# A change to a kernel

A Trainium2 kernel in raw Bass. Each change is traced through the code before it is run; then its result is given, and at the end why.

## The inputs

From the reference program:

~~~python
D_MODEL = 1024
BATCH = 1
SEQ = 256
DEPTH = 2
SSD_EXPAND = 2
SSD_D_INNER = SSD_EXPAND * D_MODEL
SSD_HEAD_DIM = 64
SSD_N_HEADS = SSD_D_INNER // SSD_HEAD_DIM
SSD_N_GROUPS = 4
SSD_HEADS_PER_GROUP = SSD_N_HEADS // SSD_N_GROUPS
SSD_D_STATE = 128
SSD_CONV_WIDTH = 4
SSD_CHUNK = 128
SSD_CONV_DIM = SSD_D_INNER + 2 * SSD_N_GROUPS * SSD_D_STATE
S5_WIDTH = D_MODEL
S5_GROUP = 16
S5_N_GROUPS = S5_WIDTH // S5_GROUP
S5_STATE = 64
S5_MIN_STEP = 0.001
S5_MAX_STEP = 0.1
S5_MAX_REAL = -1e-4
FFN_HIDDEN = 2816
RMS_EPS = 1e-6
IN_PROJ_DIM = SSD_D_INNER + SSD_CONV_DIM + SSD_N_HEADS + S5_WIDTH + 2 * D_MODEL
SPLITS = list(np.cumsum([SSD_D_INNER, SSD_CONV_DIM, SSD_N_HEADS, S5_WIDTH, D_MODEL]))
HEAD_DIM = 64
MIX_HEADS = 12
MIX_WIDTH = MIX_HEADS * HEAD_DIM
MEM_HEADS = 4
MEM_WIDTH = MEM_HEADS * HEAD_DIM
MEM_LEN = 256
CONV_WIDTH = 3
ROPE_DIM = HEAD_DIM // 4
ROPE_THETA = 500000.0
MOBA_BLOCK = 256
MOBA_TOPK = 3
MOBA_Q_CHUNK = 16
D_FF = 2816
N_EXPERTS = 8
def setup_inputs(seed=0):
    out = dict(first_inputs(seed))
    for name, value in second_inputs(seed + 1).items():
        if name != "x":
            out[name + "_2"] = value
    return out
def setup_inputs(seed=0):
    import zlib
    import numpy as np
    out = dict(_drawn_inputs(seed))
    spreads = {}
    factors = {'s5_lambda_re': 200.0,
     'ffn2_post_g': 2.894,
     's5_lambda_im': 22.128,
     's5_b_re': 32.28,
     's5_b_im': 29.122,
     's5_c_re': 30.408,
     's5_c_im': 27.168,
     's5_log_step': 24.528}
    for name, (base, spread) in spreads.items():
        noise = np.random.default_rng([zlib.crc32(name.encode()), seed]).standard_normal(out[name].shape)
        drawn = base * np.exp(spread * noise) if base else spread * noise
        out[name] = jnp.asarray(drawn.astype(out[name].dtype))
    for name, factor in factors.items():
        out[name] = (out[name] * factor).astype(out[name].dtype)
    return out
~~~

## The kernel

This version passes the check below. Parts that the changes do not touch are left out, as marked.

~~~python
from collections import defaultdict
from contextlib import ExitStack, contextmanager
import numpy as np
import concourse.bass as bass
from concourse import mybir
F32 = mybir.dt.float32
F32R = mybir.dt.float32r
BF16 = mybir.dt.bfloat16
I32 = mybir.dt.int32
ALU = mybir.AluOpType
ACT = mybir.ActivationFunctionType
AX_X = mybir.AxisListType.X
MULT, ADD, SUB, MIN, MAX, EQ = ALU.mult, ALU.add, ALU.subtract, ALU.min, ALU.max, ALU.is_equal
P = 128
T = 256
D = 1024
DT = D // P
DEPTH = 2
HID = 2816
STEPS = HID // 256
# ... lines 21 to 26 left out
RING = 3
# ... lines 28 to 49 left out
B_MEM, B_INA = 0, 4
B_WO1 = B_INA + 10
B_FFN = B_WO1 + 4
B_KV = B_FFN + 3 * STEPS
B_Q = B_KV + 6
B_WO2 = B_Q + 4
# ... lines 56 to 92 left out
    put("first", (N_EXPERTS - np.arange(N_EXPERTS))[None, :])
    return c
def causal_mask():
# ... lines 96 to 102 stand in the diff
        "sum_added": 2, "picked": 1, "y_copied": 1, "scatter_ready": 1, "down_used": 11, "gathered": 1,
        "front_used": 11, "back_used": 11, "hidden_turned": 11, "scatter_turned": 1, "scattered": 1, "raw_a":
        128, "raw_b": 64, "raw_c": 128, "front_in_1": 128, "back_in_1": 128, "front_in_2": 96, "back_in_2": 96,
        "down_in_1": 64, "down_in_2": 48, "hi_ready": 33, "xh_ready": 2, "moe_silu": 11, "kh_ready": 11,
        "dve_step": 1},
    "pass": {
        "front_ready": 88, "back_ready": 88, "down_ready": 88, "x_ready": 16, "staged": 88, "hidden_ready": 88,
        "sum_added": 16, "picked": 9, "y_copied": 8, "scatter_ready": 8, "down_used": 88, "gathered": 8,
        "front_used": 88, "back_used": 88, "hidden_turned": 88, "scatter_turned": 8, "scattered": 8, "raw_a":
        1024, "raw_b": 512, "raw_c": 1024, "front_in_1": 1024, "back_in_1": 1024, "front_in_2": 768,
# ... lines 113 to 119 stand in the diff
        "group_sq": 4, "acc_read": 2, "chunk_used": 123, "prm_psum": 1, "turned": 12, "gate_a": 22, "up_a": 22,
        "s5_psum": 1, "c_psum": 8, "in_psum": 8, "local_psum": 8, "e_psum": 8, "y5_psum": 8, "dtok_psum": 1,
        "gm_psum": 4, "cum_psum": 16, "xt_psum": 8, "y_psum": 16, "group_sum": 4},
    "moe_step": {
        "staged": 1, "front_ready": 1, "back_ready": 1, "down_ready": 1, "hidden_ready": 1, "down_used": 1,
# ... lines 125 to 138 left out
    def due(self, name, n=1):
        self.seen[name] += n
        return self._value(self.seen, name)
    def one(self, name):
        self.given[name] += 1
        return 1
# ... lines 145 to 148 left out
    def last(self, name):
        return self._value(self.given, name)
    @contextmanager
    def loop(self, eng, n, where):
        before = [dict(k) for k in (self.seen, self.given)]
# ... lines 154 to 177 left out
def build(nc, a, out):
    ctx = ExitStack()
    with ctx:
# ... lines 181 to 185 left out
        H = sb("H", [P, 2, D])
# ... lines 187 to 194 left out
        G = sb("G", [P, 16, T])
        conv_in = sb("conv_in", [P, 2, 2, T + 3])
        conv_out = sb("conv_out", [P, 2, 2, T])
        gain = conv_out[:, :, :, :].rearrange("p a b n -> p (a b n)")
# ... lines 199 to 208 left out
        eps = sb("eps", [P, 5])
        sums = sb("sums", [P, 3, 2])
        zero_bf = sb("zero_bf", [1, P], BF16)
        PS = ctx.enter_context(nc.psum_tensor("PS", [P, 8, 512], F32))
# ... lines 213 to 226 left out
        weighted, scaled, unused = by_token(U5[:, :, :]), by_token(G[:, 0:8, :]), by_token(G[:, 8:16, :])
        weighted_2, unused_2 = wk(0, 2, D), wk(4096, 2, D)
        BY_TOKEN, OUT_BY_TOKEN = (PS[:, b:b + 4, :].rearrange("p (t b) n -> p t (b n)", t=2) for b in (0, 4))
# ... lines 230 to 270 left out
        ins = flat(XC[:, 8:12, :]).rearrange("p (w n) -> p w n", w=8)
# ... lines 272 to 285 left out
        gmask = wk(3072, 2, 384)
        xt = wk(3840, 2, 2 * T)
# ... lines 288 to 294 stand in the diff
                 "gm_psum gm_ready xt_psum xt_ready cum_psum decay_ready masked y_psum y_ready "
                 "group_sq group_sum group_root group_ready acc_read glu_ready "
# ... lines 297 to 300 left out
                 "act_step dve_step pool_step pool_waited sp_waited out_sent").split()
        s = {n: ctx.enter_context(nc.semaphore(n)) for n in names}
        LANDED = ("raw_a", "raw_b", "raw_c")
# ... lines 304 to 314 left out
        def _(sp):
            n = Count()
            def load(slot, src, cols=2048, alone=False):
                sp.wait_ge(s["weights_ready"], n.due("weights_ready"))
                if alone:
                    sp.sem_inc(s["sp_waited"], 1)
                sp.dma_start(raw[:, slot, 0:cols].rearrange("p (k n) -> p k n", k=src.shape[1]), src)\
# ... lines 322 to 326 left out
            def load_gain(row):
                sp.dma_start(gain, row.to_broadcast([P, D])).then_inc(s["gain_in"], 16)
            def load_shift(row):
                sp.dma_start(shift, row.to_broadcast([P, D])).then_inc(s["gain_in"], 16)
# ... lines 331 to 341 left out
            def load_gains(l):
                row = 0
                for name in ("ffn1_pre_g", "ffn1_post_g", "mix_pre_g", "mix_post_g", "ffn2_pre_g", "ffn2_post_g",
                             "ssd_norm_g", "s5_d", "ssd_conv_b"):
                    src = a[name][l].rearrange("(k p) -> k p", p=P)
                    sp.dma_start(prm_rows[row:row + src.shape[0], 0, :], src).then_inc(s["gains_in"], 16)
                    row += src.shape[0]
                sp.dma_start(prm_rows[0:96, 1, :], a["ssd_conv_w"][l].rearrange("w (k p) -> (w k) p", p=P))\
                  .then_inc(s["gains_in"], 16)
# ... lines 351 to 367 left out
            sp.dma_start(H[:, :, :], a["x"][0].rearrange("(t p) d -> p t d", p=P)).then_inc(s["x_in"], 16)
            sp.dma_start(con[:, :], a["consts"]).then_inc(s["consts_in"], 16)
            load_gains(0)
            for l in range(DEPTH):
                ffn1 = a["ffn1_w_gate"][l], a["ffn1_w_up"][l], a["ffn1_w_down"][l]
                ffn_step(*ffn1, 0)
                sp.wait_ge(s["h_ready"], n.due("h_ready", 2))
# ... lines 375 to 388 left out
                for kind, i in GLU_ORDER:
                    src = chunk_r(a["w_branch_b"][l], 256 * i) if kind == "b" else \
# ... lines 391 to 402 left out
                sp.wait_ge(s["h_ready"], n.due("h_ready", 2))
# ... lines 404 to 431 left out
            sp.wait_ge(s["h_ready"], n.due("h_ready", 2))
# ... lines 433 to 436 left out
            for i in range(6):
                if i == 3:
                    sp.wait_ge(s["h_ready"], n.due("h_ready", 2))
# ... lines 440 to 471 left out
            for kind in ("front", "back"):
                sp.wait_ge(s["weights_ready"], n.due("weights_ready"))
                load_half(kind, 0, 0, MOE_RAW[kind][0], MOE_LANDED[kind][0])
            sp.wait_ge(s["weights_ready"], n.due("weights_ready"))
# ... lines 476 to 478 left out
            sp.wait_ge(s["h_ready"], n.due("h_ready", 2))
# ... lines 480 to 494 left out
            for t in range(2):
                sp.wait_ge(s["h_ready"], n.due("h_ready"))
                sp.dma_start(out[0][t * P:(t + 1) * P, :], H[:, t, :]).then_inc(s["out_sent"], 16)
            sp.wait_ge(s["out_sent"], n.due("out_sent", 32))
        @block.tensor
        def _(pe):
# ... lines 501 to 503 left out
            def warm(bank, count):
                for _ in range(count):
                    mm(PS[:, bank, 0:256], cst("ident"), con[:, 0:256], start=True, stop=True, skip_group_check=True)
# ... lines 507 to 510 left out
            def col_tile(dst, slot, u, width=256, tokens=T, fresh=False):
                for k in range(DT):
                    if fresh and k % 2 == 0:
                        pe.wait_ge(s["x_ready"], n.due("x_ready"))
                    last = product(dst, slot, x_hi[:, k, 0:tokens], x_lo[:, k, 0:tokens], k * width + u * P, k == 0)
                return last
            def c_chunk(c, tiles=2, width=256, fresh=False):
# ... lines 518 to 522 left out
                pe.wait_ge(s["weights_ready"], n.due("weights_ready"))
                for u in range(tiles):
                    last = col_tile(PS[:, bank, u * T:(u + 1) * T], c % RING, u, width, fresh=fresh and u == 0)
                last.then_inc(s["chunk_used"], n.one("chunk_used"))
# ... lines 527 to 531 left out
            def r_tile(slot, kt, k):
                for o in range(DT):
                    last = product(ACC[:, o, :], slot, k_hi[:, k, :], k_lo[:, k, :], kt * D + o * P, False)
                return last
            def r_chunk(c, i):
                pe.wait_ge(s["weights_ready"], n.due("weights_ready"))
                for kt in range(2):
                    pe.wait_ge(s["staged"], n.due("staged"))
                    last = r_tile(c % RING, kt, (2 * i + kt) % 4)
                last.then_inc(s["chunk_used"], n.one("chunk_used"))
            def token_chunk(c, i, bank=0):
                slot = c % RING
                pe.wait_ge(s["weights_ready"], n.due("weights_ready"))
                for kt in range(2):
                    pe.wait_ge(s["staged"], n.due("staged"))
                    for t in range(2):
                        hi, lo = (x[:, (2 * i + kt) % 4, t * P:(t + 1) * P] for x in (k_hi, k_lo))
                        for left, right in ((hi, w_hi), (hi, w_lo), (lo, w_hi)):
# ... lines 550 to 555 stand in the diff
                    pe.wait_ge(s[event], n.due(event))
                    for k in range(DT):
                        last = nc.tensor.transpose(ACC[:, k, t * P:(t + 1) * P], src[:, t, k * P:(k + 1) * P], cst("ident"))
                        if t and k % 2:
                            last.then_inc(s["turned"], n.one("turned"))
# ... lines 561 to 564 left out
            def sum_features(src, bank, tiles=DT):
                for k in range(tiles):
                    last = mm(PS[:, bank, 0:T], cst("ones"), src[:, k, :], start=(k == 0), stop=(k == tiles - 1))
                return last
            def turn_row(dst, src):
                return mm(dst, src, cst("ident", 32, 0, 32), start=True, stop=True, skip_group_check=True)
# ... lines 571 to 576 left out
            def ffn(rows=False):
                def step(first=False, turned=False):
                    pe.wait_ge(s["weights_ready"], n.due("weights_ready"))
                    col_tile(PS[:, 4, 0:T], 0, 0, fresh=first).then_inc(s["gate_a"], n.one("gate_a"))
                    if first:
                        zero_acc()
                    pe.wait_ge(s["weights_ready"], n.due("weights_ready"))
                    col_tile(PS[:, 5, 0:T], 1, 0).then_inc(s["up_a"], n.one("up_a"))
                    col_tile(PS[:, 6, 0:T], 0, 1).then_inc(s["chunk_used"], n.one("chunk_used"))
                    if turned:
                        pe.wait_ge(s["s5c_ready"], n.due("s5c_ready"))
                    col_tile(PS[:, 7, 0:T], 1, 1).then_inc(s["chunk_used"], n.one("chunk_used"))
# ... lines 589 to 687 left out
            def mixer():
# ... lines 689 to 718 left out
                pe.wait_ge(s["x_ready"], n.due("x_ready", 2))
# ... lines 720 to 729 left out
                warm(6, 10)
# ... lines 731 to 733 left out
            pe.sem_inc(s["chunk_used"], RING)
            n.given["chunk_used"] += RING
            n.due("weights_ready", RING)
            pe.wait_ge(s["consts_in"], 16)
            pe.wait_ge(s["setup_done"], n.due("setup_done"))
            with n.loop(pe, DEPTH, "layer"):
                pe.wait_ge(s["gains_in"], n.due("gains_in", 16 * 10))
                for i in range(2):
                    last = nc.tensor.transpose(PS[:, 7, 96 * i:96 * i + 96], prm_rows[0:96, i, :], cst("ident", 96, 0, 96))
                last.then_inc(s["prm_psum"], n.one("prm_psum"))
# ... lines 744 to 753 stand in the diff
                for k in range(DT):
                    hi, lo = (x[:, k, t * P:(t + 1) * P] for x in (x_hi, x_lo))
                    whi, wlo = (x[:, slot, k * 256:(k + 1) * 256] for x in (w_hi, w_lo))
# ... lines 757 to 760 left out
            def v_chunk(c):
# ... lines 762 to 766 left out
                pe.wait_ge(s["weights_ready"], n.due("weights_ready"))
                for t in range(2):
                    last = row_tile(PS[:, bank, t * T:(t + 1) * T], c % RING, t)
                last.then_inc(s["chunk_used"], n.one("chunk_used"))
            def turn_tokens(src):
                for k in range(DT):
                    for t in range(2):
                        last = nc.tensor.transpose(PS[:, 4 + k // 2, (k % 2) * T + t * P:(k % 2) * T + (t + 1) * P],
                                                   src[:, t, k * P:(k + 1) * P], cst("ident"))
                    if k % 2:
                        last.then_inc(s["turned"], n.one("turned"))
            def attention(heads, wait):
# ... lines 779 to 808 left out
                for p in range(pairs):
# ... lines 810 to 813 left out
                    if p == 0:
                        warm(6, wait)
# ... lines 816 to 819 left out
            n.due("h_ready", 6 * DEPTH)
            pe.wait_ge(s["mem_in"], n.due("mem_in", 16))
            turn_tokens(x_tok)
            for l in range(2):
                c_chunk(B_MEM + 2 * l, fresh=(l == 0))
                if l:
                    pe.wait_ge(s["h_ready"], n.peek("h_ready", 2))
                    pe.wait_ge(s["params2_in"], n.due("params2_in", 16 * 4))
                    nc.tensor.transpose(PS[:, 7, 0:ROWS2], prm_rows[0:ROWS2, 0, :], cst("ident", ROWS2, 0, ROWS2))\
                      .then_inc(s["prm_psum"], n.one("prm_psum"))
                    turn_stream(H, "h_ready")
# ... lines 831 to 834 left out
            pe.wait_ge(s["prm_ready"], n.due("prm_ready"))
            attention(heads_a, 15)
# ... lines 837 to 846 stand in the diff
                for t in tiles:
                    if swaps[0] >= 2:
# ... lines 849 to 859 left out
            warm(0, 8)
            swap(rope_at[10])
            pe.wait_ge(s["roped"], n.due("roped", 2))
            attention(heads_b, 5)
# ... lines 864 to 870 stand in the diff
                for k in (2 * b, 2 * b + 1):
                    for t in range(2):
# ... lines 873 to 875 left out
            warm(6, 4)
# ... lines 877 to 884 left out
            warm(6, 3)
            pe.wait_ge(s["routed"], n.due("routed"))
            passes = pe.value_load(n_pass[0:1, :].bitcast(I32), min_val=1, max_val=2)
            def gather(turned=True):
                if not turned:
                    pe.wait_ge(s["picked"], n.due("picked"))
                for k in range(DT):
                    for t in range(2):
                        last = mm(PS[:, 2 + k // 4, (k % 4) * P:(k % 4 + 1) * P], H[:, t, k * P:(k + 1) * P],
# ... lines 894 to 905 left out
            def half(kind, k0):
# ... lines 907 to 925 left out
            def down():
                d_ = MOE_SLOT["down"]
                pe.wait_ge(s["down_ready"], n.due("down_ready"))
                pe.wait_ge(s["staged"], n.due("staged"))
# ... lines 930 to 964 left out
            pe.wait_ge(s["weights_ready"], n.due("weights_ready", 2))
            with n.loop(pe, passes, "pass"):
# ... lines 967 to 970 left out
                pe.wait_ge(s["x_ready"], n.due("x_ready", 2))
# ... lines 972 to 974 left out
                with n.loop(pe, N_EXPERTS - 1, "expert"):
                    with n.loop(pe, STEPS - 3, "moe_step"):
                        step()
                    step(turns=True, gathers=True)
                    pe.wait_ge(s["x_ready"], n.due("x_ready", 2))
                    step()
                    step(scatters=True)
                with n.loop(pe, STEPS - 3, "moe_step"):
# ... lines 983 to 985 left out
                warm(3, 8)
# ... lines 987 to 989 left out
        def _(act):
            n = Count()
            fn = nc.scalar.activation
            pos = [-1]
            run = [0]
            def convert(slot, transfers=1):
                act.wait_ge(s[LANDED[slot]], n.due(LANDED[slot], 16 * transfers))
                act.wait_ge(s["chunk_used"], n.due("chunk_used"))
                pos[0] += 1
                fn(w_hi[:, slot, :], raw[:, slot, :], ACT.Copy).then_inc(s["hi_ready"], n.one("hi_ready"))
            def wait_used(c):
# ... lines 1001 to 1022 stand in the diff
                    act.wait_ge(s["turned"], n.due("turned"))
                    for k in (2 * b, 2 * b + 1):
                        last = fn(x_hi[:, k, :], ACC[:, k, :], ACT.Copy, scale=prm[:, g0 + k:g0 + k + 1])
# ... lines 1026 to 1038 stand in the diff
                    fn(act_out[:, 0, :], PS[:, 4, 0:T], ACT.Silu).then_inc(s["silu_done"], n.one("silu_done"))
                    wait_used(pos[0] + 1)
                    fn(act_out[:, 1, :], PS[:, 6, 0:T], ACT.Silu).then_inc(s["silu_done"], n.one("silu_done"))
                    for slot in range(slots):
                        convert(slot)
                    n.due("staged", 2)
                done = 0
                for j in sorted({*parts, STEPS - 2}):
                    with n.loop(act, j + 1 - done, "step"):
                        step(RING)
                    pos[0] += RING * (j - done)
# ... lines 1050 to 1053 left out
            def evict(dst, func):
                wait_used(pos[0] + 1)
# ... lines 1056 to 1062 left out
            def s5_angles():
                act.wait_ge(s["s5_step"], n.due("s5_step"))
                fn(s5row[:, 9, :], s5row[:, 8, :], ACT.Sin)
                fn(s5row[:, 10, :], s5row[:, 8, :], ACT.Abs).then_inc(s["act_step"], n.one("act_step"))
                act.wait_ge(s["act_step"], n.last("act_step"))
                fn(s5row[:, 10, :], s5row[:, 10, :], ACT.Sin, scale=-1.0, bias=eps[0:32, 1:2])\
                    .then_inc(s["s5_exp"], n.one("s5_exp"))
            def s5_tables():
                act.wait_ge(s["turns_ready"], n.due("turns_ready"))
                x, size, _ = turns
                fn(size, x, ACT.Abs).then_inc(s["act_step"], n.one("act_step"))
# ... lines 1074 to 1076 left out
                act.wait_ge(s["act_step"], n.last("act_step"))
# ... lines 1078 to 1087 left out
            def s5_inputs(t):
                act.wait_ge(s["in_psum"], n.due("in_psum"))
                view = lambda x: x.rearrange("p (w g n) -> p w g n", w=8, g=2)
                src, dst = view(PS[:, 0:2, :].rearrange("p b n -> p (b n)")), view(ins.rearrange("p w n -> p (w n)"))
# ... lines 1092 to 1114 left out
            def last_tap(i):
                wait_used(pos[0] + 1)
                if i not in CONV_ORDER[:2]:
                    act.wait_ge(s["silu_conv"], n.last("silu_conv"))
                for u in range(2):
                    t = 2 * i + u
                    fn(conv_out[:, i % 2, u, :], PS[:, 4 + run[0] % 2, u * T:(u + 1) * T], ACT.Identity,
                       scale=prm[:, 168 + t:169 + t], bias=prm[:, 72 + t:73 + t])
# ... lines 1123 to 1132 left out
            def ssd_decay(i):
# ... lines 1134 to 1137 left out
                for h in range(4):
# ... lines 1139 to 1144 left out
                    fn(d[:, T:T + P], row[:, P:T], ACT.Relu, scale=-1.0, bias=dt_tok[:, 3, hd:hd + 1])\
                        .then_inc(s["act_step"], n.one("act_step"))
                    act.wait_ge(s["act_step"], n.last("act_step"))
                    dd = d.rearrange("p (a n) -> p a n", n=P)[:, 0:3:2, :]
                    fn(dd, dd, ACT.Exp, scale=-1.0).then_inc(s["decay_ready"], n.one("decay_ready"))
# ... lines 1150 to 1153 left out
            def mixer():
                run[0] = 0
                for k, (kind, i) in enumerate(TICKS):
# ... lines 1157 to 1171 left out
                    if kind == "u":
                        wait_used(pos[0] + 1)
# ... lines 1174 to 1176 left out
                    if kind == "d":
                        wait_used(pos[0] + 1)
# ... lines 1179 to 1186 left out
                    if kind == "z":
                        if i < 2:
                            act.wait_ge(s["silu_conv"], n.last("silu_conv"))
                        wait_used(pos[0] + 1)
# ... lines 1191 to 1201 left out
                for g in range(GROUPS):
# ... lines 1203 to 1205 left out
                    fn(group_squares[g % 2], XC[:, 4 * g:4 * g + 4, :], ACT.Square)\
# ... lines 1207 to 1210 left out
                for i in range(2):
                    fn(x_hi[:, 4 * i:4 * i + 4, :], U5[:, 4 * i:4 * i + 4, :], ACT.Copy)\
                        .then_inc(s["xh_ready"], n.one("xh_ready"))
                for i in range(8):
                    convert((C_A + i) % RING)
                n.due("staged", 16)
                run[0] = 0
                for k, (kind, i) in enumerate(GLU_ORDER):
                    if kind == "v":
                        if i >= 2:
                            act.wait_ge(s["staged"], n.due("staged", 2))
# ... lines 1222 to 1225 left out
                n.due("staged", 4)
                for i in range(3):
                    convert((C_OUT + i) % RING)
                n.due("staged", 8)
            act.wait_ge(s["setup_done"], n.due("setup_done"))
            near_root()
            for l in range(DEPTH):
                pre_norm(0, (2,) if l else (0, 1, 2))
                pos[0] = -1
                ffn({3: (s5_exps,), 4: (s5_angles,), 6: (s5_tables,)})
# ... lines 1236 to 1242 stand in the diff
            run[0] = 0
            def split_stream(bank=0):
                for b in range(4):
                    act.wait_ge(s["turned"], n.due("turned"))
                    fn(flat(x_hi[:, 2 * b:2 * b + 2, :]), PS[:, bank + b, :], ACT.Copy)\
                        .then_inc(s["xh_ready"], n.one("xh_ready"))
            def layer_norm(split=True, late=None):
# ... lines 1250 to 1257 stand in the diff
                    convert(late)
            def attention(heads):
                pairs = len(heads) // 2
                for p in range(pairs + 2):
                    if p < pairs:
                        b = p % 2
                        act.wait_ge(s["att_max"], n.due("att_max"))
                        for u in range(2):
                            for t in range(2):
                                src = probs[:, b, u, t, :] if heads[2 * p][5] else PS[:, 2 * b + u, t * T:(t + 1) * T]
                                i = 2 * u + t
                                last = fn(probs[:, b, u, t, :], src, ACT.Exp, scale=ATTN_SCALE,
                                          bias=att_small[:, b, 4 + i:5 + i], accum_out=att_small[:, b, 8 + i:9 + i])
# ... lines 1271 to 1284 left out
            pos[0] = -1
            act.wait_ge(s["rope_ang"], n.due("rope_ang"))
            fn(rope_sin, rope_a, ACT.Sin)
            fn(rope_b, rope_a, ACT.Abs).then_inc(s["act_step"], n.one("act_step"))
            act.wait_ge(s["act_step"], n.last("act_step"))
            fn(rope_cos, rope_b, ACT.Sin, scale=-1.0, bias=eps[:, 1:2]).then_inc(s["rope_table"], n.one("rope_table"))
            for l in range(2):
                for i in range(2):
                    evict(G[:, 4 * i + 2 * l:4 * i + 2 * l + 2, :], ACT.Copy)
                    if l == 1 and i == 1:
                        act.wait_ge(s["prm_psum"], n.due("prm_psum"))
                        fn(prm[:, 0:ROWS2], PS[:, 7, 0:ROWS2], ACT.Copy).then_inc(s["prm_ready"], n.one("prm_ready"))
# ... lines 1297 to 1321 left out
            for b in range(4):
                act.wait_ge(s["turned"], n.due("turned"))
                fn(flat(squares[:, 2 * b:2 * b + 2, :]), PS[:, b, :], ACT.Copy).then_inc(s["logit_ready"], n.one("logit_ready"))
# ... lines 1325 to 1329 left out
            def expert_inputs():
                act.wait_ge(s["gathered"], n.due("gathered"))
                for i in range(2):
                    fn(x_hi[:, 4 * i:4 * i + 4, 0:P], PS[:, 2 + i, :].rearrange("p (k n) -> p k n", n=P), ACT.Copy)\
                        .then_inc(s["xh_ready"], n.one("xh_ready"))
# ... lines 1335 to 1365 left out
            act.wait_ge(s["chunk_used"], n.due("chunk_used"))
            with n.loop(act, passes, "pass"):
# ... lines 1368 to 1373 left out
                with n.loop(act, N_EXPERTS - 1, "expert"):
                    for j in range(2, STEPS - 1):
                        step(j)
                    step(STEPS - 1, inputs=True, turns=True)
                    step(0, copies=True)
                    step(1)
                for j in range(2, STEPS - 1):
                    step(j)
                step(STEPS - 1, turns=True)
                hidden_high()
                y_copy()
            layer_norm(split=False)
        @block.vector
        def _(dve):
            n = Count()
            v = nc.vector
            tt, ts, stt = v.tensor_tensor, v.tensor_scalar, v.scalar_tensor_tensor
            pos = [-1]
            def then(ins):
                ins.then_inc(s["dve_step"], n.one("dve_step"))
                dve.wait_ge(s["dve_step"], n.last("dve_step"))
            def convert(slot):
                dve.wait_ge(s["hi_ready"], n.due("hi_ready"))
                tt(w_lo[:, slot, :], raw[:, slot, :], w_hi[:, slot, :].bitcast(F32), SUB)\
                    .then_inc(s["weights_ready"], n.one("weights_ready"))
                n.due("chunk_used")
                pos[0] += 1
            def wait_used(c):
                dve.wait_ge(s["chunk_used"], n.peek("chunk_used", c - pos[0]))
            def low_parts(src):
                for i in range(2):
# ... lines 1405 to 1416 stand in the diff
                    convert(slots[0])
                if g0 == 0:
                    dve.wait_ge(s["prm_ready"], n.due("prm_ready"))
                for b in range(4):
                    dve.wait_ge(s["xh_ready"], n.due("xh_ready"))
                    for k in (2 * b, 2 * b + 1):
                        ins = stt(x_lo[:, k, :], ACC[:, k, :], prm[:, g0 + k:g0 + k + 1], x_hi[:, k, :].bitcast(F32), MULT, SUB)
# ... lines 1424 to 1437 stand in the diff
                make(k_hi[:, k, 0:tokens])
                then(make(stage[:, k % 2, 0:tokens]))
                tt(k_lo[:, k, 0:tokens], stage[:, k % 2, 0:tokens], k_hi[:, k, 0:tokens].bitcast(F32), SUB)\
                    .then_inc(s["staged"], n.one("staged"))
            def ffn(parts={}):
                def step(slots):
                    for u in range(2):
                        dve.wait_ge(s["silu_done"], n.due("silu_done"))
                        if u == 0:
                            dve.wait_ge(s["up_a"], n.due("up_a"))
                        else:
                            wait_used(pos[0] + 2)
# ... lines 1450 to 1453 left out
                for j in sorted({*parts, STEPS - 2}):
                    with n.loop(dve, j + 1 - done, "step"):
                        step(RING)
                    pos[0] += RING * (j - done)
# ... lines 1458 to 1557 left out
            def s5_projections():
                re, im = power[:, 0], power[:, 1]
                turned = lambda x: x.rearrange("p k q -> p q k")
# ... lines 1561 to 1675 left out
            def ssd_outputs(i):
                dve.wait_ge(s["c_evicted"], n.due("c_evicted"))
                for u in range(2):
# ... lines 1679 to 1681 left out
                    stt(XC[:, t, :], XC[:, t, :], 0.5, zbuf[i % 3][:, u, :], MULT, MULT).then_inc(s["y_ready"], n.one("y_ready"))
# ... lines 1683 to 1692 left out
            def split_inputs(src, c0, count=4, prepare=None):
                for i in range(5):
                    if i < 4:
# ... lines 1696 to 1699 left out
                        for u in range(2):
                            t = 2 * i + u
                            then(v.tensor_copy(k_hi[:, t % 4, :], src[:, t, :]))
                            tt(k_lo[:, t % 4, :], src[:, t, :], k_hi[:, t % 4, :].bitcast(F32), SUB)\
                                .then_inc(s["staged"], n.one("staged"))
# ... lines 1705 to 1775 left out
            v.memset(eps[:, 0:1], RMS_EPS)
            v.memset(eps[:, 1:2], HALF_PI)
            v.memset(eps[:, 2:3], LN_EPS)
            v.memset(eps[:, 3:4], 4 * RMS_EPS)
            v.memset(conv_in[:, :, :, :], 0.0)
            v.memset(zero_bf[:, :], 0.0).then_inc(s["setup_done"], n.one("setup_done"))
            dve.sem_inc(s["weights_ready"], RING)
            n.given["weights_ready"] += RING
            dve.wait_ge(s["x_in"], 16)
            dve.sem_inc(s["h_ready"], 2)
            n.given["h_ready"] += 2
            for l in range(DEPTH):
                pre_norm(0, (2,) if l else (0, 1, 2))
                pos[0] = -1
                tables_at = lambda *tiles: tuple((lambda t=t: s5_table(t)) for t in tiles)
                ffn({2: (s5_rows_a,), 3: (s5_rows_b,), 4: (s5_rows_c,), 5: (s5_columns, s5_turns), 6: (s5_powers,),
                     7: (s5_projections,), 8: (lambda: s5_bvecs(0), *tables_at(0)), 9: (*tables_at(1, 2, 3), lambda: v.memset(local, 0.0))})
# ... lines 1793 to 1799 stand in the diff
            def then_on(ins, event):
                ins.then_inc(s[event], n.one(event))
                dve.wait_ge(s[event], n.last(event))
            def split_stream(bank=0):
                for b in range(4):
# ... lines 1805 to 1820 stand in the diff
                    split_stream()
                if late is not None:
                    convert(late)
            def attention(heads):
                pairs = len(heads) // 2
                for p in range(pairs + 1):
# ... lines 1827 to 1838 left out
                    if p:
                        b = (p - 1) % 2
                        dve.wait_ge(s["att_exp"], n.due("att_exp"))
                        then(v.reciprocal(att_small[:, b, 0:4], att_small[:, b, 8:12]))
# ... lines 1843 to 1857 left out
            then(stt(rope_a, rope_b, -TWO_PI_HI, rope_a, MULT, ADD))
            then(stt(rope_a, rope_b, -TWO_PI_LO, rope_a, MULT, ADD))
# ... lines 1860 to 1865 left out
            dve.wait_ge(s["prm_ready"], n.due("prm_ready"))
            n.due("c_evicted", 4 + 6)
            for i in range(10):
                if i >= 7:
# ... lines 1870 to 1873 left out
                    for w in range(3):
                        for t in (2 * i - 14, 2 * i - 13):
# ... lines 1876 to 1878 left out
                            else:
                                ins = stt(tapped[:, t, :], gated[:, t, w:w + T], tap, tapped[:, t, :], MULT, ADD)
# ... lines 1881 to 1883 left out
                convert((B_INA + i) % RING)
            then(ins)
# ... lines 1886 to 1896 stand in the diff
                for t in tiles:
                    dve.wait_ge(s["rope_psum"], n.due("rope_psum"))
# ... lines 1899 to 1903 left out
                convert((B_KV + i) % RING)
                rope(rope_at.get(i, ()))
# ... lines 1906 to 1913 stand in the diff
                    ins = ts(pick[:, t, :], cst("iota", P, 0, P), cur[:, t:t + 1], None, EQ)
                return ins
# ... lines 1916 to 1918 left out
            def small(i):
# ... lines 1920 to 1922 left out
            def top(values, i, dst):
                then(v.tensor_reduce(small(i), values, AX_X, MAX))
                then(tt(dst, values, wide(i), EQ))
                then(tt(dst, dst, first, MULT))
                then(v.tensor_reduce(small(i + 1), dst, AX_X, MAX))
# ... lines 1928 to 1932 left out
            then(stt(rest, top1, -1e30, lg, MULT, ADD))
            top(rest, 2, top2)
            tt(small(4), small(2), small(0), SUB).then_inc(s["gate_diff"], n.one("gate_diff"))
            then_on(tt(chosen, top1, top2, ADD), "masks_ready")
            dve.wait_ge(s["route_exp"], n.due("route_exp"))
            then(ts(small(6), small(5), 1.0, None, ADD))
            then(v.reciprocal(small(6), small(6)))
            then(tt(small(7), small(6), small(5), MULT))
# ... lines 1941 to 1962 left out
            def expert_inputs():
                for i in range(2):
                    dve.wait_ge(s["xh_ready"], n.due("xh_ready"))
                    tt(x_lo[:, 4 * i:4 * i + 4, 0:P], PS[:, 2 + i, :].rearrange("p (k n) -> p k n", n=P),
                       x_hi[:, 4 * i:4 * i + 4, 0:P].bitcast(F32), SUB).then_inc(s["x_ready"], n.one("x_ready"))
# ... lines 1968 to 1976 left out
            def hidden_low():
                dve.wait_ge(s["kh_ready"], n.due("kh_ready"))
                tt(k_lo[:, 0:2, 0:P], PS[:, 6, 0:T].rearrange("p (k n) -> p k n", n=P),
                   k_hi[:, 0:2, 0:P].bitcast(F32), SUB).then_inc(s["staged"], n.one("staged"))
# ... lines 1981 to 2042 left out
            def then(ins):
                ins.then_inc(s["pool_step"], n.one("pool_step"))
                pool.wait_ge(s["pool_step"], n.last("pool_step"))
# ... lines 2046 to 2077 left out
~~~

## The check

Each version is built for the chip and then run in the instruction-level simulator with its race detector on. The run must end, and the outputs must be finite and agree with the reference within bounds. A version can fail by a data race, a semaphore race, a deadlock, NaN or inf, wrong values, a read of memory that it has not written, or a refusal by the build. The simulator fills memory that was never written with NaN and refuses most reads of bytes that still belong to an earlier tile. The race detector takes semaphore waits and drains, with what follows from them, as order. Queue order serves between TensorE's matmuls and transposes, except in the row-tile case below; on another engine it does not order a compute instruction's write after an earlier compute instruction's read, whatever the distance. It also counts as data races, when nothing orders them, two engines on one PSUM bank and 32-partition quadrant, reads included; two matmuls from different row tiles of one tiling mode into one bank and quadrant; and two Pool instructions in which different Q7 cores both read or both write the same 16 partitions, the cores being counted from each operand's start partition. A wait on an engine's compute instruction covers its earlier compute instructions. Most reads of SBUF or PSUM bytes last written under another tensor's name are refused, padding included.

## Change 1, to the kernel above

~~~diff
--- before.py
+++ after.py
@@ -96,7 +96,7 @@
     return np.where(np.arange(T)[None, :] <= np.arange(T)[:, None], 0.0, -1e30).astype(np.float32)
 PER = {
     "step": {
-        "weights_ready": 3, "staged": 2, "chunk_used": 3, "gate_a": 1, "up_a": 1, "raw_a": 16, "raw_b": 16,
+        "weights_ready": 3, "staged": 2, "chunk_used": 3, "half_summed": 1, "gate_a": 1, "up_a": 1, "raw_a": 16, "raw_b": 16,
         "raw_c": 16, "hi_ready": 3, "silu_done": 2, "dve_step": 2},
     "expert": {
         "front_ready": 11, "back_ready": 11, "down_ready": 11, "x_ready": 2, "staged": 11, "hidden_ready": 11,
@@ -113,7 +113,7 @@
         "back_in_2": 768, "down_in_1": 512, "down_in_2": 384, "hi_ready": 264, "xh_ready": 16, "moe_silu": 88,
         "kh_ready": 88, "dve_step": 10},
     "layer": {
-        "weights_ready": 123, "gains_in": 160, "prm_ready": 1, "scaled_ready": 6, "x_ready": 14, "staged": 76,
+        "weights_ready": 123, "half_summed": 26, "gains_in": 160, "prm_ready": 1, "scaled_ready": 6, "x_ready": 14, "staged": 76,
         "s5_ready": 1, "s5c_ready": 1, "c_ready": 8, "b_ready": 8, "c_evicted": 41, "cv_ready": 8, "in_ready":
         8, "local_masked": 8, "e_read": 8, "h5_ready": 8, "y5_done": 8, "dt_rows_ready": 1, "silu_conv": 12,
         "dtok_ready": 1, "decay_ready": 32, "xt_ready": 8, "masked": 32, "gm_ready": 4, "y_ready": 16,
@@ -288,7 +288,7 @@
         b_raw = XC[:, 4:8, :].rearrange("p k n -> p (k n)").rearrange("p (r q c) -> p r q c", r=2, c=16)
         c_raw = XC[:, 0:4, :].rearrange("p k n -> p (k n)").rearrange("p (r q n) -> p r q n", r=2, n=64)
         names = ("raw_a raw_b raw_c hi_ready weights_ready chunk_used consts_in x_in params_in params_done "
-                 "gains_in prm_psum prm_ready setup_done h_ready squared rooted xh_ready x_ready gain_in weighed scaled_ready turned logit_ready "
+                 "gains_in prm_psum prm_ready setup_done h_ready half_summed rooted xh_ready x_ready gain_in scaled_ready turned logit_ready "
                  "gate_a up_a silu_done staged c_evicted tap_done silu_conv c_ready c_psum b_ready in_psum in_ready cv_ready "
                  "local_psum local_masked damping_ready e_psum e_read turns_ready table_ready h5_ready y5_psum y5_done "
                  "s5_exp s5_step s5_psum s5_ready s5c_ready dt_step dt_act dt_rows_ready dtok_psum dtok_ready "
@@ -550,6 +550,8 @@
                             for b in range(2):
                                 last = mm(PS[:, bank + 2 * t + b, :], left, right[:, slot, kt * D + 512 * b:kt * D + 512 * (b + 1)],
                                           start=False, stop=True, skip_group_check=True)
+                        if kt == 1 and t == 0:
+                            last.then_inc(s["half_summed"], n.one("half_summed"))
                 last.then_inc(s["chunk_used"], n.one("chunk_used"))
             def turn_stream(src, event):
                 for t in range(2):
@@ -744,10 +746,10 @@
                 pe.wait_ge(s["prm_ready"], n.due("prm_ready"))
                 turn_stream(scaled, "scaled_ready")
                 ffn(rows=True)
-                warm(4, 16)
+                warm(4, 10)
                 turn_stream(scaled, "scaled_ready")
                 mixer()
-                warm(0, 16)
+                warm(0, 10)
                 turn_stream(scaled, "scaled_ready")
                 ffn()
             def row_tile(dst, slot, t):
@@ -837,10 +839,10 @@
             zero_acc()
             for i in range(4):
                 token_chunk(B_WO1 + i, i)
-            warm(4, 16)
+            warm(4, 10)
             turn_stream(H, "h_ready")
             ffn()
-            warm(4, 16)
+            warm(4, 10)
             turn_stream(H, "h_ready")
             swaps = [0]
             def swap(tiles):
@@ -864,7 +866,7 @@
             zero_acc()
             for i in range(4):
                 token_chunk(B_WO2 + i, i)
-            warm(4, 16)
+            warm(4, 10)
             turn_stream(H, "h_ready")
             for b in range(4):
                 pe.wait_ge(s["logit_ready"], n.due("logit_ready"))
@@ -1001,22 +1003,20 @@
                 act.wait_ge(s["chunk_used"], n.peek("chunk_used", c - pos[0]))
             def near_root():
                 fn(eps[:, 4:5], eps[:, 0:1], ACT.Sqrt)
-            def root(bias, scale):
+            def root(src, t, small, scale, spare=unused, **how):
+                fn(spare[:, t, :], src[:, t, :], ACT.Square, accum_out=sums[:, 0, t:t + 1], **how)\
+                    .then_inc(s["act_step"], n.one("act_step"))
                 act.wait_ge(s["act_step"], n.last("act_step"))
-                fn(sums[:, 1, :], sums[:, 0, :], ACT.Sqrt, bias=eps[:, bias:bias + 1], scale=scale)\
+                fn(sums[:, 1, t:t + 1], sums[:, 0, t:t + 1], ACT.Sqrt, bias=eps[:, small:small + 1], scale=scale)\
                     .then_inc(s["rooted"], n.one("rooted"))
-            def square_sum(src, t, event, spare=unused, **how):
-                last = fn(spare[:, t, :], src[:, t, :], ACT.Square, accum_out=sums[:, 0, t:t + 1], **how)
-                last.then_inc(s[event], n.one(event))
             def pre_norm(g0, slots):
-                for t in range(2):
-                    act.wait_ge(s["h_ready"], n.due("h_ready"))
-                    square_sum(H, t, "act_step")
                 if g0 == 0:
                     act.wait_ge(s["prm_psum"], n.due("prm_psum"))
                     fn(prm[:, :], PS[:, 7, 0:192], ACT.Copy).then_inc(s["prm_ready"], n.one("prm_ready"))
                     act.wait_ge(s["prm_ready"], n.last("prm_ready"))
-                root(0, 1.0 / D)
+                for t in range(2):
+                    act.wait_ge(s["h_ready"], n.due("h_ready"))
+                    root(H, t, 0, 1.0 / D)
                 if len(slots) > 1:
                     convert(slots[0])
                 for b in range(4):
@@ -1026,13 +1026,14 @@
                     last.then_inc(s["xh_ready"], n.one("xh_ready"))
                 for slot in slots[-2:]:
                     convert(slot)
-            def post_norm(half, acc=BY_TOKEN):
+            def post_norm(half, acc=BY_TOKEN, chunks=STEPS):
                 near_root()
-                wait_used(pos[0] + 1)
-                square_sum(acc, 0, "squared")
-                act.wait_ge(s["weighed"], n.due("weighed"))
-                square_sum(acc, 1, "act_step")
-                root(3 if half else 0, (4.0 if half else 1.0) / D)
+                for t in range(2):
+                    if t == 0:
+                        act.wait_ge(s["half_summed"], n.due("half_summed", chunks))
+                    else:
+                        wait_used(pos[0] + 1)
+                    root(acc, t, 3 if half else 0, (4.0 if half else 1.0) / D)
             def ffn(parts={}):
                 def step(slots):
                     act.wait_ge(s["gate_a"], n.due("gate_a"))
@@ -1236,7 +1237,7 @@
                 post_norm(True)
                 pre_norm(16, (2,))
                 mixer()
-                post_norm(False, OUT_BY_TOKEN)
+                post_norm(False, OUT_BY_TOKEN, 4)
                 pre_norm(32, ((C_OUT + 3) % RING,))
                 ffn()
                 post_norm(True)
@@ -1250,8 +1251,7 @@
                 near_root()
                 for t in range(2):
                     act.wait_ge(s["centered"], n.due("centered"))
-                    square_sum(H, t, "act_step", unused_2, bias=sums[:, 2, t:t + 1])
-                root(2, 1.0 / D)
+                    root(H, t, 2, 1.0 / D, unused_2, bias=sums[:, 2, t:t + 1])
                 if split:
                     split_stream()
                 if late is not None:
@@ -1405,12 +1405,12 @@
                     dve.wait_ge(s["xh_ready"], n.due("xh_ready"))
                     tt(x_lo[:, 4 * i:4 * i + 4, :], src[:, 4 * i:4 * i + 4, :], x_hi[:, 4 * i:4 * i + 4, :].bitcast(F32), SUB)\
                         .then_inc(s["x_ready"], n.one("x_ready"))
-            def inverse_root():
+            def inverse_root(t):
                 dve.wait_ge(s["rooted"], n.due("rooted"))
-                then(v.reciprocal(sums[:, 1, :], sums[:, 1, :]))
+                then(v.reciprocal(sums[:, 1, t:t + 1], sums[:, 1, t:t + 1]))
             def pre_norm(g0, slots):
-                inverse_root()
                 for t in range(2):
+                    inverse_root(t)
                     ts(scaled[:, t, :], H[:, t, :], sums[:, 1, t:t + 1], None, MULT)\
                         .then_inc(s["scaled_ready"], n.one("scaled_ready"))
                 if len(slots) > 1:
@@ -1424,14 +1424,14 @@
                     ins.then_inc(s["x_ready"], n.one("x_ready"))
                 for slot in slots[-2:]:
                     convert(slot)
-            def post_norm(acc=BY_TOKEN):
+            def post_norm(acc=BY_TOKEN, chunks=STEPS):
                 dve.wait_ge(s["gain_in"], n.due("gain_in", 16))
+                dve.wait_ge(s["half_summed"], n.due("half_summed", chunks))
+                tt(weighted[:, 0, :], acc[:, 0, :], gain, MULT)
                 wait_used(pos[0] + 1)
-                tt(weighted[:, 1, :], acc[:, 1, :], gain, MULT).then_inc(s["weighed"], n.one("weighed"))
-                dve.wait_ge(s["squared"], n.due("squared"))
-                tt(weighted[:, 0, :], acc[:, 0, :], gain, MULT)
-                inverse_root()
+                tt(weighted[:, 1, :], acc[:, 1, :], gain, MULT)
                 for t in range(2):
+                    inverse_root(t)
                     stt(H[:, t, :], weighted[:, t, :], sums[:, 1, t:t + 1], H[:, t, :], MULT, ADD)\
                         .then_inc(s["h_ready"], n.one("h_ready"))
             def stage_k(k, make, tokens=T):
@@ -1793,7 +1793,7 @@
                 post_norm()
                 pre_norm(16, (2,))
                 mixer()
-                post_norm(OUT_BY_TOKEN)
+                post_norm(OUT_BY_TOKEN, 4)
                 pre_norm(32, ((C_OUT + 3) % RING,))
                 ffn()
                 post_norm()
@@ -1805,16 +1805,18 @@
                     dve.wait_ge(s["xh_ready"], n.due("xh_ready"))
                     tt(flat(x_lo[:, 2 * b:2 * b + 2, :]), PS[:, bank + b, :], flat(x_hi[:, 2 * b:2 * b + 2, :]).bitcast(F32), SUB)\
                         .then_inc(s["x_ready"], n.one("x_ready"))
-            def layer_norm(src, split=True, late=None):
+            def layer_norm(src, chunks=0, split=True, late=None):
                 for t in range(2):
+                    if chunks and t == 0:
+                        dve.wait_ge(s["half_summed"], n.due("half_summed", chunks))
+                    if chunks and t == 1:
+                        wait_used(pos[0] + 1)
                     then(stt(H[:, t, :], H[:, t, :], ALPHA, src[:, t, :], MULT, ADD, accum_out=sums[:, 0, t:t + 1]))
                     then_on(ts(sums[:, 2, t:t + 1], sums[:, 0, t:t + 1], -1.0 / D, None, MULT), "centered")
                 dve.wait_ge(s["gain_in"], n.due("gain_in", 32))
                 for t in range(2):
-                    ins = stt(weighted_2[:, t, :], H[:, t, :], sums[:, 2, t:t + 1], gain, ADD, MULT)
-                then(ins)
-                inverse_root()
-                for t in range(2):
+                    then(stt(weighted_2[:, t, :], H[:, t, :], sums[:, 2, t:t + 1], gain, ADD, MULT))
+                    inverse_root(t)
                     stt(H[:, t, :], weighted_2[:, t, :], sums[:, 1, t:t + 1], shift, MULT, ADD)\
                         .then_inc(s["h_ready"], n.one("h_ready"))
                 if split:
@@ -1886,11 +1888,9 @@
             n.due("c_evicted")
             attention(heads_a)
             split_inputs(XC, B_WO1, 3)
-            wait_used(B_WO1 + 3)
-            layer_norm(BY_TOKEN, late=(B_WO1 + 3) % RING)
+            layer_norm(BY_TOKEN, 4, late=(B_WO1 + 3) % RING)
             ffn()
-            wait_used(pos[0] + 1)
-            layer_norm(BY_TOKEN, late=2)
+            layer_norm(BY_TOKEN, STEPS, late=2)
             dve.wait_ge(s["rope_table"], n.due("rope_table"))
             swaps = [0]
             def rope(tiles):
@@ -1906,8 +1906,7 @@
             rope(rope_at[10])
             attention(heads_b)
             split_inputs(XC, B_WO2, 3)
-            wait_used(B_WO2 + 3)
-            layer_norm(BY_TOKEN, split=False)
+            layer_norm(BY_TOKEN, 4, split=False)
             first = cst("first")[:, None, :].to_broadcast([P, 2, N_EXPERTS])
             def gather_pick():
                 for t in range(2):
~~~

### Trace

1. Hunks, in order.
- `PER["step"]` gains `half_summed: 1`; `PER["layer"]` gains `half_summed: 26`.
- Semaphores: `squared` and `weighed` removed, `half_summed` added.
- PE `token_chunk`: increments `half_summed` after the `kt == 1, t == 0` matmuls.
- Five `warm(.,16)` calls become `warm(.,10)`: banks 4, 0, 4, 4, 4.
- ACT: `root` and `square_sum` merge into a per-`t` `root` (Square into `spare[:, t]`, accumulator `sums[:,0,t]`, Sqrt into `sums[:,1,t]`); `rooted` rises twice per norm. The `prm` copy moves ahead of the `h_ready` waits.
- ACT `post_norm`: `t=0` waits on `half_summed`, `t=1` on `chunk_used`; the mixer call passes 4.
- ACT `layer_norm`: per-`t` root.
- DVE `inverse_root(t)`, `pre_norm` per `t`.
- DVE `post_norm`: waits on `half_summed`, multiplies `acc[:,0]`, waits on `chunk_used`, multiplies `acc[:,1]`.
- DVE `layer_norm`: `chunks` argument; the `wait_used` calls move inside.

2. Counts of `half_summed`. One increment per `token_chunk`. An ffn has STEPS = 2816 // 256 = 11 steps; the out projection has 4 chunks. Per layer 11 + 4 + 11 = 26, which agrees with `PER["layer"]`. ACT and DVE wait at 11, 15, 26 in layer 0 and 37, 41, 52 in layer 1. DVE `layer_norm` then waits at 56, 67, 71. The ffn's call of `token_chunk` is left out; `"step": half_summed 1` with `staged: 2` fits one call per step. No increment is seen missing, so no deadlock follows from this count.

3. Counts of `rooted`. ACT gives two per norm through `n.one`, DVE takes two through `n.due` in `pre_norm`, `post_norm` and `layer_norm`. ACT and DVE run their layers as Python `for l in range(DEPTH)`, and the printed `"step"` table holds no `rooted`. Producer and consumer agree.

4. Banks. `BY_TOKEN` is `PS[:, 0:4]` arranged `p (t b) n -> p t (b n)` with t=2. So `acc[:,0]` is banks 0 and 1, `acc[:,1]` banks 2 and 3, over all 128 partitions. `OUT_BY_TOKEN` gives banks 4-5 and 6-7. In `token_chunk` the target is `PS[:, bank + 2*t + b]`. Order in the last chunk: kt0 t0, kt0 t1, kt1 t0 (increment), kt1 t1 (`chunk_used`). Does PE still write banks 0-1 after `half_summed` reaches 11? The Trainium skill, "TensorE: Matmul & The Clock Gate", states that matmuls start and end in program order. The remaining six matmuls go to banks 2-3. Readers of `acc[:,0]` are therefore clear of the chunk's own writes.

5. The waits removed from `post_norm`. Before the change both engines waited on `chunk_used` and then crossed over:
- ACT `square_sum(acc, 0, "squared")` read banks 0-1 while DVE `tt(weighted[:, 1, :], acc[:, 1, :], ...)` read banks 2-3.
- ACT waited on `weighed` before reading banks 2-3.
- DVE waited on `squared` before reading banks 0-1.

These two semaphores kept ACT and DVE on different banks. Both are gone.

6. New `post_norm`, layer 0, first call, `half_summed` = 11.
- ACT: `act.wait_ge(s["half_summed"], ...)` at 11, then `fn(spare[:, 0, :], src[:, 0, :], ACT.Square, accum_out=...)` with `src = acc`, reading banks 0-1, all four quadrants.
- DVE: waits `gain_in`, then `dve.wait_ge(s["half_summed"], ...)` at 11, then `tt(weighted[:, 0, :], acc[:, 0, :], gain, MULT)`, reading banks 0-1, all four quadrants.

Does anything order the two reads? ACT's Square increments `act_step`, which only ACT waits on in the printed lines. DVE's first wait on an ACT event in this function is `rooted` inside `inverse_root(0)`, which comes after both `tt`. DVE's `tt` increments nothing. `gain_in` is given by SP's DMA, and that load is not ordered after ACT's read, since it is issued without an event from this Square. Both reads are released by the same PE increment. The Trainium skill, "PSUM — Partial Sum Buffer", states that two different engines on one bank and quadrant collide, a ScalarE read with a VectorE read included. The check counts this as a data race. It is present on every schedule, since no wait links the two instructions.

7. The same for `t=1`. ACT `wait_used(pos[0] + 1)` then Square of `acc[:,1]`; DVE `wait_used(pos[0] + 1)` then `tt(weighted[:, 1, :], acc[:, 1, :], ...)`. Both read banks 2-3 after the same `chunk_used` value with no wait between them. That is a second conflict. It repeats on banks 4-7 for `OUT_BY_TOKEN` and in all six `post_norm` calls.

8. What runs earlier: `pre_norm(0, ...)` in layer 0. ACT waits `prm_psum`, copies bank 7 into `prm`, waits `prm_ready`, then roots. PE gives `prm_psum` after `gains_in`, with no need of `scaled_ready`, so no cycle arises. Layer 1: the copy overwrites `prm` now without first waiting on `h_ready`. DVE's reads of `prm` in ffn2's `pre_norm` precede its later `weights_ready` and `staged` increments, which PE waits on before `prm_psum`, so the write is covered through PE. Bank 7 was last read by DVE before `staged`, likewise covered. The read of `eps` follows `setup_done`. DVE's `reciprocal` on `sums[:,1,0]` and ACT's Sqrt into `sums[:,1,1]` touch different elements. Nothing fails before the first `post_norm`.

9. `sums` in `post_norm`. ACT writes `sums[:,1,0]` after `half_summed`; DVE's earlier read in `pre_norm` preceded `scaled_ready`, which PE waited on. Ordered. DVE's `stt` reads `weighted[:, t]` after `then(reciprocal)`, and a wait on that instruction covers the earlier `tt`.

10. `layer_norm`. Only DVE reads PSUM there; ACT squares `H`. ACT's accumulator write to `sums[:,0,t]` follows `centered`, which follows DVE's read of it. DVE's final write of `H[:, t]` follows `rooted` for that `t`, hence ACT's read of `H[:, t]`. `wait_used(pos[0] + 1)` replaces `B_WO1 + 3`; `split_inputs(XC, B_WO1, 3)` appears to leave `pos` at `B_WO1 + 2`, but its convert lines are left out. The `warm` banks are unchanged and only the counts shrink. This part comes later in any case.

11. Build. Operands keep their engines and memories; the `tt` has one PSUM input. No tile grows, and the semaphore count falls by one. `[P,1]` slices of `sums` are fp32 and aligned.

12. Weighing. The build should pass and the counts match. The first fault met is the unordered pair of reads of banks 0-1 by ScalarE and VectorE in the first `post_norm` of layer 0, certain on every schedule, followed by the pair on banks 2-3. The forecast is a failure by data race, as a PSUM bank conflict.

Verdict before the run: it fails with a data race (chance of passing: 3 in 100).

### Result

The version failed with a data race.

~~~text
PsumBankConflict: PSUM bank conflict (core 0): Activation READ(PS) and the earlier DVE READ(PS) both use PSUM bank 0, partitions 0-31, and nothing orders them: the earlier instruction is DVE instruction #228 and engine Activation is only synchronized with DVE instructions through #225.
Prior Instruction I-12437 : DVE TensorTensor wait:S[half_summed]>=11 out=[dt.float32@U5_set:[[2048, 128], [1, 1024]]] in=[dt.float32@PS_set:[[4096, 128], [1, 1024]], dt.float32@conv_out_set:[[1024, 128], [1, 1024]]] op=AluOpType.mult 
Current Instruction I-9235 : ACT Activation wait:S[half_summed]>=11 out=[dt.float32@G_set+2048:[[4096, 128], [1, 1024]], dt.float32@sums_set:[[6, 128], [1, 1]]] in=[dt.float32@PS_set:[[4096, 128], [1, 1024]], 0, 1, 0] func=ActivationFunctionType.Square  update:S[act_step]++1
~~~

## Trying a fix

Steps 6 and 7 found it: ACT I-9235 and DVE I-12437 both read bank 0 after `half_summed` 11. The repair must order each half's two readers. In DVE `post_norm`, waiting for that half's `rooted` before its `tt` does so without restoring whole-row norms.

~~~diff
--- before.py
+++ after.py
@@ -1427,10 +1427,11 @@
             def post_norm(acc=BY_TOKEN, chunks=STEPS):
                 dve.wait_ge(s["gain_in"], n.due("gain_in", 16))
-                dve.wait_ge(s["half_summed"], n.due("half_summed", chunks))
-                tt(weighted[:, 0, :], acc[:, 0, :], gain, MULT)
-                wait_used(pos[0] + 1)
-                tt(weighted[:, 1, :], acc[:, 1, :], gain, MULT)
                 for t in range(2):
+                    if t == 0:
+                        dve.wait_ge(s["half_summed"], n.due("half_summed", chunks))
+                    else:
+                        wait_used(pos[0] + 1)
                     inverse_root(t)
+                    then(tt(weighted[:, t, :], acc[:, t, :], gain, MULT))
                     stt(H[:, t, :], weighted[:, t, :], sums[:, 1, t:t + 1], H[:, t, :], MULT, ADD)\
                         .then_inc(s["h_ready"], n.one("h_ready"))
~~~

`rooted` for a half follows ACT's `Square` of it, so DVE's read of those banks comes after; ACT's second `Square` uses the other pair. ACT waits on no DVE event inside `post_norm`, so no cycle arises. `then` orders `weighted` before `stt`, adding two `dve_step` counts outside the printed loops. The first `h_ready` may now precede the last `chunk_used`, and a fault hidden in left-out lines or the earlier `prm` copy remains possible. A pass is likely. Chance of passing: 83 in 100.

The patched version passed the check.

The run confirms that the pair on banks 0-1 is ordered and that no second fault showed; the patched version was not run on a chip. The patch cures the fault at both halves and in all `post_norm` calls. It gives up DVE's multiply beside ACT's Square of the same half, and waits a little longer than needed: `rooted` also covers the Sqrt. `layer_norm` needs no such mend.

## Why change 1 failed

The rule that decides the case comes from the Trainium skill, "PSUM — Partial Sum Buffer": two engines must not access one bank and quadrant at once, read against read included. Before the change, `squared` and `weighed` kept the two readers on opposite bank pairs.

A chip would likely be harmed (not run): one increment releases both reads, and that page reports `PSUM_COLLISION` and wrong read data for overlapping ScalarE and VectorE reads.

The trace in hindsight. Step 6 decided it, and the message confirms the value 11 of step 2 and bank 0 of step 4. Step 10 is false in "Only DVE reads PSUM there": ACT's `layer_norm` calls `split_stream`, which reads `PS[:, bank + b, :]` after `turned`. Step 7's second conflict is unreported because the run stopped first; the patched version does not have it. Left-out lines carried, among others, step 2 (the `token_chunk` calls of the ffn and of the out projection), step 6 (where `load_gain` is issued), step 8 (bank 7's last reader) and step 10 (`pos`). The message settles step 6, and shows for step 2 only that the wait for 11 was met; the patched version keeps the lines of steps 2, 8 and 10, and its pass settles them for the simulator only.

To carry over. When a change removes semaphores between ScalarE and VectorE and lets both wait on the same TensorE increment, list the PSUM banks each then reads. Accesses to one bank and quadrant by different engines must be ordered, two reads included, by a wait or by what follows from other waits.
